# A change to a kernel

A Trainium2 kernel in raw Bass. Each change is traced through the code before it is run; then its result is given, and at the end why.

## The inputs

From the reference program:

~~~python
D_MODEL = 1024
BATCH = 1
SEQ = 256
DEPTH = 2
DEC_BATCH = 8
DEC_SEQ = 4
PAST_LEN = 2048
PAGE_SIZE = 128
N_A_LAYERS = DEPTH // 2
N_B_LAYERS = DEPTH - N_A_LAYERS
N_DENSE = (DEPTH + 1) // 2
N_MOE = DEPTH // 2
RW_HEAD_DIM = 64
RW_HEADS = D_MODEL // RW_HEAD_DIM
RW_LORA_DECAY = 64
RW_LORA_ICLR = 64
RW_LORA_GATE = 160
RW_GN_EPS = 64e-5
N_HEADS = 16
HEAD_DIM = D_MODEL // N_HEADS
N_KV_HEADS = 4
HEADS_PER_KV = N_HEADS // N_KV_HEADS
N_BRANCH = 3
CMP_BLOCK = 32
CMP_STRIDE = 16
CMP_RATIO = CMP_BLOCK // CMP_STRIDE
CMP_HIDDEN = HEAD_DIM
SLC_BLOCK = 64
SLC_TOP = 16
WINDOW = 512
SLC_QBLOCK = 64
WIN_QBLOCK = 128
ATTN_SCALE = HEAD_DIM ** -0.5
D_FF = 2816
N_EXPERTS = 8
TOP_K = 2
MOE_BLOCK = 128
RMS_EPS = 1e-6
kernel_name = 'rwkv7_yoco_nsa_moe_decode_step'
~~~

The reference program's inputs, by name, type and shape:

~~~text
x_prompt: float32 [1, 256, 1024]
x_sample: float32 [8, 4, 1024]
cache_cmp_kv: float32 [160, 128, 2, 4, 64]
cache_slc_kv: float32 [160, 128, 2, 4, 64]
state_win_kv: float32 [8, 512, 2, 4, 64]
state_wkv: float32 [1, 8, 16, 64, 64]
state_shift: float32 [1, 8, 1024]
page_table: int32 [8, 16]
norm_g: float32 [2, 2, 1024]
rw_mix: float32 [1, 6, 1024]
rw_vec: float32 [1, 7, 1024]
rw_w_rkv: float32 [1, 3, 1024, 1024]
rw_w_o: float32 [1, 1024, 1024]
rw_decay_w1: float32 [1, 1024, 64]
rw_decay_w2: float32 [1, 64, 1024]
rw_iclr_w1: float32 [1, 1024, 64]
rw_iclr_w2: float32 [1, 64, 1024]
rw_gate_w1: float32 [1, 1024, 160]
rw_gate_w2: float32 [1, 160, 1024]
ffn_w_gate: float32 [1, 1024, 2816]
ffn_w_up: float32 [1, 1024, 2816]
ffn_w_down: float32 [1, 2816, 1024]
moe_router: float32 [1, 1024, 8]
moe_w_gate: float32 [1, 8, 1024, 2816]
moe_w_up: float32 [1, 8, 1024, 2816]
moe_w_down: float32 [1, 8, 2816, 1024]
kv_norm_g: float32 [1024]
w_kv: float32 [1024, 1536]
k_norm_g: float32 [3, 64]
cmp_pe: float32 [2, 32, 64]
cmp_w1: float32 [2, 32, 64, 64]
cmp_w2: float32 [2, 64, 64]
w_qg: float32 [1, 1024, 1072]
q_norm_g: float32 [1, 64]
w_o: float32 [1, 1024, 1024]
~~~

## The kernel

This version passes the check below. Parts that the changes do not touch are left out, as marked.

~~~python
import math
from contextlib import ExitStack
import concourse.bass as bass
from concourse import mybir
ALU = mybir.AluOpType
ACT = mybir.ActivationFunctionType
F32 = mybir.dt.float32
I32 = mybir.dt.int32
AX = mybir.AxisListType.X
P = 128
D = 1024
DC = D // P
NP = 256
NB, DS = 8, 4
NS = NB * DS
NT = NP + NS
HD = 64
NH = D // HD
# ... lines 19 to 36 left out
    def __init__(self, eng, sem, value=0):
        self.eng, self.sem, self.value = eng, sem, value
# ... lines 39 to 50 left out
    def sb(self, name, shape, dt=F32, side="left"):
        return self.ctx.enter_context(self.nc.sbuf_tensor(f"{self.name}.{name}", shape, dt, side=side))
    def bank(self, name, shape=(P, 512)):
        return self.ctx.enter_context(self.nc.psum_tensor(f"{self.name}.{name}", list(shape), F32))
    def sem(self, name):
        sem = self.ctx.enter_context(self.nc.semaphore(f"{self.name}.{name}"))
        self.ctx.callback(self.nc.gpsimd.sem_clear, sem)
        return sem
    def block(self):
        return self.ctx.enter_context(self.nc.Block())
def stage_load(nc, G, io):
    with Scope(nc, "load") as s:
        xr = s.sb("x_rows", [P, 3, D])
# ... lines 64 to 133 left out
def stage_norm(nc, G, name, gamma, xn, ahead, work, bank, keep=None):
    with Scope(nc, name) as s:
# ... lines 136 to 143 left out
        def _(act):
# ... lines 145 to 147 left out
            nc.scalar.activation(std, ss, ACT.Sqrt, scale=1.0 / D, bias=G.eps[:, 0:1]).then_inc(rooted, 1)
# ... lines 149 to 162 left out
def stage_rwkv_in(nc, G, R, io, idle):
    with Scope(nc, "rin") as s:
# ... lines 165 to 167 left out
        big = s.sb("w_rkv", [P, 2, DC, D])
        w1 = {"w": s.sb("dw1", [P, DC, 64]), "a": s.sb("aw1", [P, DC, 64]), "g": s.sb("gw1", [P, DC, 160])}
        w2 = {"w": s.sb("dw2", [64, D]), "a": s.sb("aw2", [64, D]), "g": s.sb("gw2", [P, D])}
        g2b = R.v[0:32].rearrange("p c t -> p (c t)")[:, 0:D]
        mid = R.r[:, 0:4, :]
        lastrow = s.sb("shift_cols", [P, DC, 9])
        shrows = idle[0:9].rearrange("p c t -> p (c t)")[:, 0:D]
# ... lines 175 to 189 left out
        done, evac = s.sem("group_done"), s.sem("group_copied")
        cols, shdma, const = s.sem("shift_cols"), s.sem("shift_out"), s.sem("const_step")
        ORDER = ("w", "a", "g", "r", "k", "v")
        READ = {"w": 3, "a": 12, "g": 22, "r": 38, "k": 46, "v": 54}
        MIX = {"r": 0, "w": 1, "k": 2, "v": 3, "a": 4, "g": 5}
        with nc.Block() as block:
# ... lines 196 to 234 left out
            def _(sp):
                sp.wait_ge(done, READ["r"])
# ... lines 237 to 242 left out
            def _(dve):
# ... lines 244 to 254 left out
                for n, name in enumerate(ORDER):
                    if n >= 2:
                        dve.wait_ge(done, READ[ORDER[n - 2]])
# ... lines 258 to 264 left out
            def _(pe):
# ... lines 266 to 271 left out
                def first(n, name, lo, m):
# ... lines 273 to 276 left out
                    last.then_inc(done, 1)
                pe.wait_ge(small_in, 7 * 16)
                pe.wait_ge(cols, 1)
                for half in range(2):
# ... lines 281 to 283 left out
                    last.then_inc(done, 1)
                for n, name in enumerate(("w", "a", "g")):
# ... lines 286 to 292 left out
                    for c in range(DC):
# ... lines 294 to 301 left out
                        last.then_inc(done, 1)
                for n, name in ((3, "r"), (4, "k"), (5, "v")):
                    pe.wait_ge(mixed, n + 1)
                    pe.wait_ge(rkv_in[(n - 3) % 2], 16 * (1 + (n == 5)))
                    for c in range(DC):
# ... lines 307 to 310 left out
                        last.then_inc(done, 1)
            @block.scalar
            def _(act):
                g = [0]
                def group():
                    g[0] += 1
                    act.wait_ge(done, g[0])
# ... lines 318 to 340 left out
def stage_derive(nc, G, R, W):
    with Scope(nc, "der") as s:
        X = s.sb("work", [P, 4, DC, NT])
# ... lines 344 to 347 left out
        rows = X[0:NS].rearrange("p a c t -> p (a c t)")[:, 0:6 * D].rearrange("p (i d) -> p i d", i=6)
# ... lines 349 to 351 left out
        done, evac = s.sem("group_done"), s.sem("group_copied")
        summed, diffd, exp1, exp2, exp3, expd = (s.sem(n) for n in ("cumulated", "cum_before", "exp1", "exp2", "exp3", "decay"))
        scaled = s.sem("scaled")
        W.rows = rows
        NV = NP // CH
        with nc.Block() as block:
            @block.vector
            def _(dve):
# ... lines 360 to 386 left out
                for c in range(DC):
                    dve.wait_ge(done, 2 * c + 1)
                    nc.vector.tensor_tensor(kk[:, c, :], kk[:, c, :], bank[(2 * c + 2) % 8][:, 0:NT], ALU.mult).then_inc(evac, 1)
                    dve.wait_ge(done, 2 * c + 2)
# ... lines 391 to 410 left out
            def _(act):
# ... lines 412 to 423 left out
                for dst in (W.vt, W.bht, W.kht):
                    for p in range(2):
                        for half in range(2):
                            g += 1
                            act.wait_ge(done, g)
                            nc.scalar.copy(dst[:, p, 512 * half:512 * half + 512], bank[(g + 1) % 8][:, :]).then_inc(evac, 1)
                for i in range(6):
                    for half in range(2):
                        g += 1
                        act.wait_ge(done, g)
                        nc.scalar.copy(rows[:, i, 512 * half:512 * half + 512], bank[(g + 1) % 8][0:NS, :]).then_inc(evac, 1)
            @block.tensor
            def _(pe):
# ... lines 437 to 448 left out
                for c in range(DC):
                    for i in (1, 2):
                        if g >= 6:
                            pe.wait_ge(evac, g - 5 if g < 8 else g - 7)
                        nc.tensor.matmul(bank[(g + 2) % 8][:, 0:NT], G.to_head[:, c, :], hs[:, i, :],
                                         start=True, stop=True).then_inc(done, 1)
                        g += 1
                pe.wait_ge(scaled, 1)
                for src in (R.v, x1, x4):
                    for p in range(2):
                        for half in range(2):
                            pe.wait_ge(evac, g - 7)
                            for c in range(4):
                                last = nc.tensor.transpose(bank[(g + 2) % 8][:, P * c:P * c + P],
                                                           src[:, 4 * half + c, P * p:P * p + P], G.ident[:, :])
                            last.then_inc(done, 1)
                            g += 1
                pe.wait_ge(expd, 1)
                for src in (R.r, R.sg, R.k, R.v, kk, b):
                    for half in range(2):
                        pe.wait_ge(evac, g - 7)
                        for c in range(4):
                            last = nc.tensor.transpose(bank[(g + 2) % 8][0:NS, P * c:P * c + P],
                                                       src[:, 4 * half + c, NP:NT], G.ident[:, :])
                        last.then_inc(done, 1)
                        g += 1
SQ = HD // 4
SAMPLE_OPS = 2 * 9 * 2 * DS
PER_LEVEL = 7
def side_uses():
    uses = {}
    def use(*names):
        for name in names:
            uses[name] = len(uses)
    for y in range(2):
        use(("fill", 0, y, 0), ("fill", 0, y, 1))
    use(("abar", 0), ("z", 0))
    for m in range(4):
        if m:
            use(("h1", m - 1, 0), ("h1", m - 1, 1), ("y2", m - 1), ("m1", m - 1, 0), ("m1", m - 1, 1), ("m2", m - 1, 0), ("m2", m - 1, 1))
        if m < 3:
            for y in range(2):
                use(("fill", m + 1, y, 0), ("fill", m + 1, y, 1))
        if m == 2:
            use(("s", 1, 0), ("s", 1, 1))
        if m == 2:
            use(("y", 1, 0), ("y", 1, 1))
        use(("g", m, 0), ("g", m, 1))
        if m < 3:
            use(("abar", m + 1), ("z", m + 1))
    use(("h1", 3, 0), ("h1", 3, 1), ("y2", 3), ("m1", 3, 0), ("m1", 3, 1), ("m2", 3, 0), ("m2", 3, 1))
    for ch in (2, 3):
        use(("s", ch, 0), ("s", ch, 1), ("y", ch, 0), ("y", ch, 1))
    return uses
def stage_wkv(nc, G, R, W, io, outer):
    W.y, W.ys = outer.sb("y", [P, 2, D]), outer.sb("y_sample", [P, DS, HD])
    with Scope(nc, "wkv") as s:
        M1, M2 = s.sb("m1", [P, 2, DC, HD]), s.sb("m2", [P, 2, DC, HD])
        Sab, S1 = s.sb("state", [P, 2, DC, HD]), s.sb("state_decayed", [P, DC, HD])
        Gt = s.sb("g", [P, 4, 2, 2, HD])
        tt, T, U = s.sb("inv_t", [P, 2, 8, CH]), s.sb("inv", [P, 2, 4, CH]), s.sb("u", [P, 2, 4, CH])
        AZ = s.sb("a_and_z", [P, 8, 2, HD])
        tmp, sav = s.sb("outer", [P, 2, SQ, HD]), s.sb("sa_sample", [P, 2, SQ])
        M, Ss = s.sb("products", [P, 2, 8, 4, CH]), s.sb("state_sample", [P, HD, HD], side="right")
        so = W.kht[0:HD, 0]
        u_bank, t_bank, tt_bank, side = ([s.bank(f"{n}{i}") for i in range(2)] for n in ("u", "t", "tt", "side"))
        uses = side_uses()
        side_mm, side_free = s.sem("side_products"), [s.sem(f"side_free{i}") for i in range(2)]
        first, u_mm, um, t_mm, t_ev, tt_mm, tt_ev = (s.sem(n) for n in (
            "first_level", "u_products", "u_masked", "inv_products", "inv_copied", "inv_t_products", "inv_t_copied"))
        dchain, sampled, s_ready = s.sem("dve_step"), s.sem("sample_ops"), s.sem("state_ready")
        st_mm, st_ev, st_in, st_out = s.sem("state_turned"), s.sem("state_copied"), s.sem("state_in"), W.st_out
        tile = lambda p: slice(P * p, P * p + P)
        chunks = tuple(slice(CH * j, CH * j + CH) for j in range(2))
        state = lambda ch: M2[:, 0] if ch == 1 else Sab[:, ch % 2]
        def side_of(key):
            return side[uses[key] % 2]
        def filled(eng, key):
            eng.wait_ge(side_mm, uses[key] + 1)
        def emptied(eng, key):
            eng.wait_ge(side_free[uses[key] % 2], uses[key] // 2 + 1)
        def reserve(pe, key):
            if uses[key] >= 2:
                pe.wait_ge(side_free[uses[key] % 2], uses[key] // 2)
        def free(ins, key):
            ins.then_inc(side_free[uses[key] % 2], 1)
        with nc.Block() as block:
            @block.tensor
            def _(pe):
                def fill(m, y):
                    for q in range(2):
                        reserve(pe, ("fill", m, y, q))
                    for n, src in enumerate((W.kt, W.bt)):
                        for cc in range(2):
                            for q in range(2):
                                for j in range(2):
                                    f, c = slice(HD * q, HD * q + HD), 4 * (m % 2) + 2 * y + cc
                                    ts = slice(P * (m // 2) + CH * j, P * (m // 2) + CH * j + CH)
                                    at = 256 * cc + P * n
                                    o = side_of(("fill", m, y, q))[chunks[j], at:at + P].rearrange("s (a t) -> s a t", a=2)
                                    last = nc.tensor.matmul(o, src[f, c, ts], W.ar[f, c, :, ts], start=True, stop=True)
                                if n == 1 and cc == 1:
                                    last.then_inc(side_mm, 1)
                def abar(m):
                    key = ("abar", m)
                    reserve(pe, key)
                    for i in range(4):
                        last = nc.tensor.transpose(side_of(key)[:, P * i:P * i + P], W.ar[:, 4 * (m % 2) + i, 0, tile(m // 2)],
# ... lines 557 to 611 left out
                def read_state(m):
                    for j in range(2):
                        reserve(pe, ("h1", m, j))
                    for st in range(2):
                        emptied(pe, ("g", m, st))
                    for c in range(4):
                        for j, r in enumerate(chunks):
                            for q in range(2):
                                o = side_of(("h1", m, j))[HD * q:HD * q + HD, CH * c:CH * c + CH]
                                last = nc.tensor.matmul(o, Gt[r, c, 0, q, :], M[r, m % 2, 2 * c + q, 3, :], start=True, stop=True)
                            if c == 3:
                                last.then_inc(side_mm, 1)
# ... lines 624 to 683 left out
                for m in range(4):
                    for l in range(1, 6):
                        for st in range(2):
                            residue(m, l, st)
                        if m and l == 1:
                            read_state(m - 1)
                            own_output(m - 1)
                        if m and l == 2:
                            state_map(m - 1, 0)
                            state_map(m - 1, 1)
                        if m and l == 3:
                            state_add(m - 1, 0)
                            state_add(m - 1, 1)
                        for st in range(2):
                            deepen(m, l, st)
                        if m < 3 and l in (3, 4):
                            fill(m + 1, l - 3)
                        if m == 2 and l == 4:
                            state_step(1)
                        if m == 2 and l == 5:
                            state_output(1)
                    if m < 3:
                        first_inverse(m + 1, 0)
                    inverse_times(m, 0)
                    if m < 3:
                        first_inverse(m + 1, 1)
                    inverse_times(m, 1)
                    if m < 3:
                        abar(m + 1)
                        z(m + 1)
                read_state(3)
                own_output(3)
                for j in range(2):
                    state_map(3, j)
                for j in range(2):
                    state_add(3, j)
                for ch in (2, 3):
                    state_step(ch)
                    state_output(ch)
                pe.wait_ge(s_ready, 3)
                for c in range(DC):
                    last = nc.tensor.transpose(t_bank[c // 4][0:HD, P * (c % 4):P * (c % 4) + P], state(4)[:, c, :], G.ident[:, :])
                last.then_inc(st_mm, 1)
            @block.vector
            def _(dve):
                step = Chain(dve, dchain)
                four = lambda m: m.unsqueeze(1).to_broadcast([P, 4, CH])
                over_k = lambda i, t: W.sv[:, i, t, :].unsqueeze(1).to_broadcast([P, SQ, HD])
                over_v = lambda ap: ap.unsqueeze(2).to_broadcast([P, SQ, HD])
                op = nc.vector.tensor_tensor
                def sample(n):
                    pair, k, x = n // 18, n % 18 // 2, n % 2
                    t, vs = pair // 2, slice(SQ * (2 * (pair % 2) + x), SQ * (2 * (pair % 2) + x) + SQ)
# ... lines 737 to 743 stand in the diff
                        last = op(o, S, over_k(4, t), ALU.mult)
                    elif k == 1:
                        last = nc.vector.reduce_sum(sav[:, x, :], o, axis=AX)
                    elif k == 2:
                        last = op(S, S, over_k(1, t), ALU.mult)
                    elif k == 3:
                        last = op(o, over_v(sav[:, x, :]), over_k(5, t), ALU.mult)
                    elif k == 4:
                        last = op(S, S, o, ALU.subtract)
                    elif k == 5:
                        last = op(o, over_v(W.sv[:, 3, t, vs]), over_k(2, t), ALU.mult)
                    elif k == 6:
                        last = op(S, S, o, ALU.add)
                    elif k == 7:
                        last = op(o, S, over_k(0, t), ALU.mult)
                    else:
                        last = nc.vector.reduce_sum(W.ys[:, t, vs], o, axis=AX)
                    last.then_inc(sampled, 1)
                def mask_products(m, y):
                    for q in range(2):
                        key = ("fill", m, y, q)
                        filled(dve, key)
                        free(op(M[:, m % 2, 4 * y + q:4 * y + 4:2], side_of(key)[:, :].rearrange("p (i a t) -> p i a t", i=2, a=4),
                                G.mask4[:, :, 0:CH].unsqueeze(1).to_broadcast([P, 2, 4, CH]), ALU.mult), key)
                def start_inverse(m, st):
                    at = M[:, m % 2, 4 * st:4 * st + 4, 2, :]
                    for q in range(2):
                        emptied(dve, ("fill", m, st, q))
                    step(op(at, at, four(G.level[:, 6, 0:CH]), ALU.add))
                    op(tt[:, m % 2, 4 * st:4 * st + 4, :], at, four(G.level[:, 0, 0:CH]), ALU.mult).then_inc(first, 1)
                def mask_residue(m, l, st):
                    dve.wait_ge(u_mm, 10 * m + 2 * (l - 1) + st + 1)
                    op(U[:, st], u_bank[st][:, 0:4 * CH].rearrange("p (h t) -> p h t", h=4), four(G.level[:, l, 0:CH]),
                       ALU.mult).then_inc(um, 1)
                def read_state(m):
                    for j in range(2):
                        key, lo = ("h1", m, j), P * (m // 2) + CH * j
                        filled(dve, key)
                        r = W.ar[:, 4 * (m % 2):4 * (m % 2) + 4, 1, lo:lo + CH]
                        free(op(r, r, side_of(key)[:, 0:4 * CH].rearrange("p (c t) -> p c t", c=4), ALU.add), key)
                def state_step(ch):
                    for m in (2 * (ch // 2), 2 * (ch // 2) + 1):
                        for j in range(2):
                            emptied(dve, ("m2", m, j))
                    if ch > 1:
                        dve.wait_ge(s_ready, ch - 1)
                    step(op(S1[:, :, :], state(ch), W.wc[:, :, ch].unsqueeze(2).to_broadcast([P, DC, HD]), ALU.mult))
                    step(op(S1[:, :, :], S1[:, :, :], M2[:, ch % 2], ALU.add))
                    for q in range(2):
                        key, f = ("s", ch, q), slice(HD * q, HD * q + HD)
                        filled(dve, key)
                        last = op(state(ch + 1)[f], S1[f], side_of(key)[f, :].rearrange("p (c v) -> p c v", c=DC), ALU.add)
                        free(last, key)
                    emptied(dve, ("s", ch, 1))
                    emptied(dve, ("s", ch, 0))
                    dve.sem_inc(s_ready, 1)
                def state_output(ch):
                    rows = slice(CH * (ch % 2), CH * (ch % 2) + CH)
                    for m in (2 * (ch // 2), 2 * (ch // 2) + 1):
                        emptied(dve, ("y2", m))
                    for q in range(2):
                        key = ("y", ch, q)
                        filled(dve, key)
                        y = W.y[rows, ch // 2, :].rearrange("t (c q v) -> t c q v", q=2, v=HD)[:, :, q, :]
                        free(op(y, y, side_of(key)[rows, :].rearrange("t (c v) -> t c v", c=DC), ALU.add), key)
# ... lines 809 to 814 stand in the diff
                            mask_residue(m, l, st)
                        if m and l == 1:
# ... lines 817 to 833 stand in the diff
            @block.scalar
            def _(act):
                def copy_inverse(m, l, st):
                    n = 10 * m + 2 * l + st + 1
                    act.wait_ge(t_mm, n)
                    nc.scalar.copy(T[:, st].rearrange("p h t -> p (h t)"), t_bank[st][:, 0:4 * CH]).then_inc(t_ev, 1)
                def copy_inverse_t(m, l, st):
                    n = 10 * m + 2 * (l - 1) + st + 1
                    act.wait_ge(tt_mm, n)
                    nc.scalar.copy(tt[:, m % 2, 4 * st:4 * st + 4, :].rearrange("p h t -> p (h t)"),
                                   tt_bank[st][:, 0:4 * CH]).then_inc(tt_ev, 1)
                def copy_side(key, dst, src):
                    filled(act, key)
                    free(nc.scalar.copy(dst, src), key)
                def abar_and_z(m):
                    by_head = lambda key: side_of(key)[:, :].rearrange("p (h f) -> p h f", f=HD)
                    copy_side(("abar", m), AZ[:, :, 0, :], by_head(("abar", m)))
# ... lines 851 to 857 stand in the diff
                def own_output(m):
                    key = ("y2", m)
                    copy_side(key, W.y[:, m // 2, 512 * (m % 2):512 * (m % 2) + 512], side_of(key)[:, :])
                def diagonal(key, dst, m, j):
                    filled(act, key)
                    for q in range(2):
                        f = slice(HD * q, HD * q + HD)
                        src = side_of(key)[f, :].rearrange("p (c q v) -> p c q v", c=4, q=2)[:, :, q, :]
                        last = nc.scalar.copy(dst[f, j, 4 * (m % 2):4 * (m % 2) + 4, :], src)
                    free(last, key)
                abar_and_z(0)
                for st in range(2):
                    copy_inverse(0, 0, st)
                for m in range(4):
                    for l in range(1, 6):
                        if m and l == 1:
                            own_output(m - 1)
                        if m and l == 2:
                            for j in range(2):
                                diagonal(("m1", m - 1, j), M1, m - 1, j)
                        if m and l == 3:
                            for j in range(2):
                                diagonal(("m2", m - 1, j), M2, m - 1, j)
                        for st in range(2):
                            if l < 5:
                                copy_inverse(m, l, st)
                            copy_inverse_t(m, l, st)
                    if m < 3:
                        for st in range(2):
                            copy_inverse(m + 1, 0, st)
                    inverse_times(m)
                    if m < 3:
                        abar_and_z(m + 1)
                own_output(3)
                for j in range(2):
                    diagonal(("m1", 3, j), M1, 3, j)
                for j in range(2):
                    diagonal(("m2", 3, j), M2, 3, j)
                act.wait_ge(st_mm, 1)
                for half in range(2):
                    nc.scalar.copy(so[:, 512 * half:512 * half + 512], t_bank[half][0:HD, :]).then_inc(st_ev, 1)
# ... lines 899 to 908 stand in the diff
                sp.wait_ge(sampled, SAMPLE_OPS)
                sp.dma_start(io["wkv_sample"][0].rearrange("b h v k -> (b h) v k"), Ss[:, :, :]).then_inc(st_out, 16)
def stage_rwkv_out(nc, G, R, W, io):
    with Scope(nc, "rout") as s:
        wo = s.sb("wo", [P, DC, D])
        ysq, yq = s.sb("y_sq", [P, 2 * NH + DS, HD]), s.sb("stats", [P, 4, 2 * NH + DS])
        rows, z = s.sb("y_rows", [NS, D]), s.sb("z", [P, DC, NT])
        bank = [s.bank(f"b{i}") for i in range(8)]
        wo_in, dchain, centred, squared = s.sem("wo_in"), s.sem("dve_step"), s.sem("centred"), s.sem("squared")
        var, rooted, normed, spread = s.sem("var"), s.sem("rooted"), s.sem("normed"), s.sem("rows_in")
        turned, zr, mm, ev = s.sem("turned"), s.sem("z_ready"), s.sem("products"), s.sem("added")
        y3 = W.y[:, :, :].rearrange("p a (h d) -> p (a h) d", d=HD)
        n1 = 2 * NH
        with nc.Block() as block:
            @block.sync
            def _(sp):
                sp.dma_start(wo[:, :, :], io["rw_w_o"][0].rearrange("(c p) n -> p c n", p=P)).then_inc(wo_in, 16)
                sp.wait_ge(normed, 1)
                for t in range(DS):
                    sp.dma_start(rows[t:NS:DS, :].rearrange("b (h d) -> b h d", d=HD), W.ys[:, t, :]).then_inc(spread, 16)
                sp.wait_ge(W.st_out, 32)
            @block.vector
            def _(dve):
                step = Chain(dve, dchain)
                nc.vector.reduce_sum(yq[:, 0, 0:n1], y3, axis=AX)
                step(nc.vector.reduce_sum(yq[:, 0, n1:], W.ys[:, :, :], axis=AX))
                step(nc.vector.tensor_scalar(yq[:, 1, :], yq[:, 0, :], 1.0 / HD, None, ALU.mult))
                nc.vector.tensor_tensor(y3, y3, yq[:, 1, 0:n1].unsqueeze(2).to_broadcast([P, n1, HD]), ALU.subtract)
                nc.vector.tensor_tensor(W.ys[:, :, :], W.ys[:, :, :], yq[:, 1, n1:].unsqueeze(2).to_broadcast([P, DS, HD]),
                                        ALU.subtract).then_inc(centred, 1)
                dve.wait_ge(squared, 1)
                nc.vector.reduce_sum(yq[:, 2, :], ysq[:, :, :], axis=AX).then_inc(var, 1)
                dve.wait_ge(rooted, 1)
                step(nc.vector.reciprocal(yq[:, 0, :], yq[:, 3, :]))
                nc.vector.tensor_tensor(y3, y3, yq[:, 0, 0:n1].unsqueeze(2).to_broadcast([P, n1, HD]), ALU.mult)
                nc.vector.tensor_tensor(W.ys[:, :, :], W.ys[:, :, :], yq[:, 0, n1:].unsqueeze(2).to_broadcast([P, DS, HD]),
                                        ALU.mult).then_inc(normed, 1)
                for n in range(5):
                    dve.wait_ge(turned, n + 1)
                    for c in range(4 if n < 4 else DC):
                        cc, p = (4 * (n % 2) + c, n // 2) if n < 4 else (c, 2)
                        w = P if n < 4 else NS
                        last = nc.vector.tensor_scalar(z[:, cc, P * p:P * p + w], bank[n][:, w * c:w * c + w],
                                                       G.pv[:, V_LNW + cc:V_LNW + cc + 1], G.pv[:, V_LNB + cc:V_LNB + cc + 1],
                                                       ALU.mult, ALU.add)
                step(last)
                step(nc.vector.tensor_tensor(z[:, :, :], z[:, :, :], W.bonus[:, :, :], ALU.add))
                nc.vector.tensor_tensor(z[:, :, :], z[:, :, :], R.g[:, :, :], ALU.mult).then_inc(zr, 1)
                for c in range(DC):
                    dve.wait_ge(mm, c + 1)
                    nc.vector.tensor_tensor(G.h[:, c, :], G.h[:, c, :], bank[c % 8][:, 0:NT], ALU.add).then_inc(ev, 1)
            @block.scalar
            def _(act):
                act.wait_ge(centred, 1)
                nc.scalar.activation(ysq[:, 0:n1, :], y3, ACT.Square)
                nc.scalar.activation(ysq[:, n1:, :], W.ys[:, :, :], ACT.Square).then_inc(squared, 1)
# ... lines 965 to 967 left out
            def _(pe):
# ... lines 969 to 974 left out
                pe.wait_ge(spread, 16 * DS)
# ... lines 976 to 992 left out
def stage_ffn(nc, G, io):
    with Scope(nc, "ffn") as s:
# ... lines 995 to 997 left out
        W = s.sb("w", [P, RING, 2 * DC * GW])
# ... lines 999 to 1007 left out
        size = lambda n: 2 * DC * GW if n < NG else count(n - NG) * D
# ... lines 1009 to 1013 left out
        def load(sp, n):
# ... lines 1015 to 1019 left out
            else:
                r = P * ROWS * (n - NG)
                for i in range(2):
                    h = count(n - NG) // 2
                    sp.dma_start(slot.rearrange("p (k n) -> p k n", n=D)[:, h * i:h * i + h],
# ... lines 1025 to 1027 left out
        with nc.Block() as block:
# ... lines 1029 to 1034 left out
            def _(pe):
# ... lines 1036 to 1050 left out
                for j in range(ND):
                    n = NG + j
                    pe.wait_ge(ready, n + 1)
                    hi, lo = (t[:, 0:size(n)].rearrange("p (k n) -> p k n", n=D) for t in (WH[:, n % 2], WL[:, n % 2]))
# ... lines 1055 to 1118 left out
def stage_kv(nc, G, K, io):
    with Scope(nc, "kv") as s:
# ... lines 1121 to 1126 left out
        mm, ev, sqr, ss, root, inv, spread, normed = (s.sem(n) for n in (
            "products", "copied", "squared", "sums", "rooted", "inverted", "spread", "normed"))
# ... lines 1129 to 1138 left out
        with nc.Block() as block:
# ... lines 1140 to 1171 left out
            def _(pe):
# ... lines 1173 to 1187 left out
                for i in range(4):
                    nc.tensor.matmul(bank[i][:, 0:NT], G.to_head[0:8, i, :], hs[:, 1, :], start=True, stop=True).then_inc(spread, 1)
# ... lines 1190 to 1217 left out
            def _(dve):
# ... lines 1219 to 1229 left out
                for i, j in enumerate(ks):
                    dve.wait_ge(spread, i + 1)
# ... lines 1232 to 1494 left out
def stage_query(nc, G, K, Q, io):
    with Scope(nc, "qry") as s:
# ... lines 1497 to 1503 left out
        mm, ev, sqr, ss, root, inv, spread, normed = (s.sem(n) for n in (
            "products", "copied", "squared", "sums", "rooted", "inverted", "spread", "normed"))
# ... lines 1506 to 1508 left out
        def ahead(sp):
            for k in range(DC // 2, DC):
                load_query(sp, io, k, w(k), w_in[1])
            sp.dma_start(wgt[:, :, :], io["w_qg"][0, :, D:D + 48].rearrange("(k p) n -> p k n", p=P)).then_inc(g_in, 16)
        with nc.Block() as block:
# ... lines 1514 to 1517 left out
            def _(pe):
# ... lines 1519 to 1538 left out
                for c in range(DC):
                    if c < 2:
                        pe.wait_ge(ev, DC + 1)
                    nc.tensor.matmul(bank[c][:, 0:NT], G.to_head[:, c, :], hs[:, 1, :], start=True, stop=True).then_inc(spread, 1)
# ... lines 1543 to 1588 left out
            def _(dve):
# ... lines 1590 to 1595 left out
                for c in range(DC):
                    dve.wait_ge(spread, c + 1)
# ... lines 1598 to 1608 left out
def stage_select(nc, G, K, Q, io):
    ROWS = 4 * 4 * DS
    with Scope(nc, "sel") as s:
# ... lines 1612 to 1614 left out
        pt, work, top = s.sb("p_t", [NCMP, 4, P]), s.sb("work", [P, NBLK]), s.sb("top", [P, 8])
        score, chosen = s.sb("score", [P, NBLK]), s.sb("chosen", [P, NBLK - 1])
        bank = [s.bank(f"b{i}") for i in range(8)]
        pstep, dstep, made, spread, sc, nm, ex = (s.sem(n) for n in (
            "pool_step", "dve_step", "made", "spread", "scores", "max_ready", "exps"))
        pn, turned, ptr, imp, cho, rows_mm, pv = (s.sem(n) for n in (
            "p_normed", "turned", "p_t_ready", "importance", "chosen", "mask_rows", "pv"))
        with nc.Block() as block:
# ... lines 1623 to 1645 left out
            def _(pe):
# ... lines 1647 to 1655 left out
                nc.tensor.matmul(bank[3][:, 0:256], tcol[:, :], t4[:, 512:768], start=True, stop=True).then_inc(spread, 1)
# ... lines 1657 to 1686 left out
            def _(dve):
# ... lines 1688 to 1699 left out
                dve.wait_ge(spread, 1)
# ... lines 1701 to 1729 left out
def turn_groups():
    table, done = {}, [0, 0]
    def add(*name, vector):
        done[vector] += 1
        table[name] = (len(table) % 3, vector, done[vector])
# ... lines 1735 to 1744 left out
def w_o_view(K):
    return K.third[:, :].rearrange("p (k n) -> p k n", n=D)
# ... lines 1747 to 1759 left out
        ring, S = [s.bank(f"turned{i}") for i in range(3)], [s.bank(f"scores{i}") for i in range(3)]
# ... lines 1761 to 2027 left out
        sa, sb, turn_bank = ([s.bank(f"{n}{i}") for i in range(2)] for n in ("late", "early", "turned"))
# ... lines 2029 to 2192 left out
def stage_route(nc, G, M, io):
    with Scope(nc, "route") as s:
# ... lines 2195 to 2199 left out
        before = s.sb("before", [P, P])
        some = s.sb("some_more", [1, 1])
        more, acc = s.sb("more_blocks", [1, 2 * NE]), s.sb("blocks_so_far", [1, 2, 2 * NE])
        tok_i, row_i, zero = s.sb("token_numbers", [P, 3], I32), s.sb("token_row", [P, NT], I32), s.sb("zero_row", [1, D])
# ... lines 2204 to 2331 left out
def load_unit(sp, M, io, unit, n):
# ... lines 2333 to 2340 left out
    else:
        for q in range(GW // P):
            sp.dma_start(raw[:, D * q:D * q + D], io["moe_w_down"][0, e, GW * g + P * q:GW * g + P * q + P, :]) \
                .then_inc(arrived, 16)
def stage_moe(nc, G, M, io):
    with Scope(nc, "moe") as s:
# ... lines 2347 to 2349 left out
        wd_hi, wd_lo = (s.sb(n, [P, 2, PAIR, D], F32R) for n in ("w_down_hi", "w_down_lo"))
        xe_hi, xe_lo = s.sb("x_block_hi", [P, 2, DC, P], F32R), s.sb("x_block_lo", [P, 2, DC, P], F32R)
        y = s.sb("y_block", [P, D])
# ... lines 2353 to 2356 left out
        xrow = s.sb("block_rows", [P, D])
# ... lines 2358 to 2361 left out
        gu, silu, hid, turned, ht_high, ht, used, y_ready, spread, added = (s.sem(n) for n in (
            "gate_up", "silu", "hidden", "hidden_turned", "hidden_t_high", "hidden_t_ready", "groups_used", "y_ready",
            "spread", "added"))
        raw_gu = lambda t, x: M.raw[:, units["gu", t, x] % RAW].rearrange("p (k n) -> p k n", n=2 * GW)
        raw_d = lambda t: M.raw[:, units["down", t] % RAW].rearrange("p (q n) -> p q n", n=D)
        def wait_raw(eng, n):
            eng.wait_ge(M.raw_in[n % RAW], 32 * (n // RAW + 1))
        with nc.Block() as block:
# ... lines 2370 to 2388 left out
            def _(pe):
# ... lines 2390 to 2440 left out
                def scatter(e, c):
# ... lines 2442 to 2447 left out
                    nc.tensor.matmul(bank[6 + c % 2][:, 0:NT], y[:, P * c:P * c + P], selt[:, :], start=True, stop=True).then_inc(spread, 1)
# ... lines 2449 to 2473 left out
            def _(act):
# ... lines 2475 to 2496 left out
                def outputs(e):
                    act.wait_ge(used, NG * (e + 1))
                    if e:
                        act.wait_ge(spread, DC * e)
# ... lines 2501 to 2528 left out
            def _(dve):
# ... lines 2530 to 2540 left out
                def sel_t(e):
                    if e:
                        dve.wait_ge(spread, DC * e)
# ... lines 2544 to 2562 left out
                def add(e, c):
                    dve.wait_ge(spread, DC * e + c + 1)
# ... lines 2565 to 2601 left out
def stage_moe_more(nc, G, M, io):
    with Scope(nc, "more") as s:
        RGU, RD, PAIR = 3, 2, GW // P
        wgu, wd = s.sb("w_gate_up", [P, RGU, DC, 2 * GW]), s.sb("w_down", [P, RD, PAIR, D])
        wgu_hi, wgu_lo = (s.sb(n, [P, 2, DC, 2 * GW], F32R) for n in ("w_gate_up_hi", "w_gate_up_lo"))
        wd_hi, wd_lo = (s.sb(n, [P, 2, PAIR, D], F32R) for n in ("w_down_hi", "w_down_lo"))
        xe_hi, xe_lo = s.sb("x_block_hi", [P, DC, P], F32R), s.sb("x_block_lo", [P, DC, P], F32R)
        y = s.sb("y_block", [P, D])
# ... lines 2610 to 2617 left out
        gu, silu, hid, turned, ht_high, ht, used, y_ready, spread, added = (s.sem(n) for n in (
            "gate_up", "silu", "hidden", "hidden_turned", "hidden_t_high", "hidden_t_ready", "groups_used", "y_ready",
            "spread", "added"))
# ... lines 2621 to 2636 left out
        with nc.Block() as block:
# ... lines 2638 to 2658 left out
            def _(pe):
# ... lines 2660 to 2679 left out
                def body(e, blk, n):
# ... lines 2681 to 2710 left out
                    for c in range(DC):
# ... lines 2712 to 2715 left out
                        nc.tensor.matmul(bank[6 + c % 2][:, 0:NT], y[:, P * c:P * c + P], selt[:, :], start=True, stop=True).then_inc(spread, 1)
                pe.sem_inc(used, NG)
                pe.sem_inc(gu, NG)
                for sem in (gathered, sel_turned, turned, spread):
# ... lines 2720 to 2722 left out
            def _(act):
# ... lines 2724 to 2735 left out
                def body(e, blk, n):
# ... lines 2737 to 2752 left out
                    act.wait_ge(spread, 1 + DC * n)
# ... lines 2754 to 2758 left out
            def _(dve):
# ... lines 2760 to 2770 left out
                def body(e, blk, n):
# ... lines 2772 to 2787 left out
                    dve.wait_ge(spread, 1 + DC * n)
# ... lines 2789 to 2801 left out
                    for c in range(DC):
                        dve.wait_ge(spread, 1 + DC * n + c + 1)
# ... lines 2804 to 2809 left out
def stage_store(nc, G, io):
    with Scope(nc, "store") as s:
        rows = s.sb("rows", [P, 3, D])
        bank = [s.bank(f"b{i}") for i in range(6)]
        turned, ev_a, ev_v, out = s.sem("turned"), s.sem("copied_act"), s.sem("copied_dve"), s.sem("y_out")
        with nc.Block() as block:
# ... lines 2816 to 2822 left out
                    last.then_inc(turned, 1)
            def copy(n, f):
                t, m = n // 2, P if n < 4 else NS
                return f(rows[0:m, t, 512 * (n % 2):512 * (n % 2) + 512], bank[n][0:m, :])
            @block.vector
            def _(dve):
                for n in range(0, 6, 2):
                    dve.wait_ge(turned, n + 1)
                    copy(n, nc.vector.tensor_copy).then_inc(ev_v, 1)
            @block.scalar
            def _(act):
                for n in range(1, 6, 2):
                    act.wait_ge(turned, n + 1)
                    copy(n, nc.scalar.copy).then_inc(ev_a, 1)
            @block.sync
            def _(sp):
                for t in range(3):
                    sp.wait_ge(ev_v, t + 1)
                    sp.wait_ge(ev_a, t + 1)
                    if t < 2:
                        sp.dma_start(io["y_prompt"][0, P * t:P * t + P, :], rows[:, t, :]).then_inc(out, 16)
                    else:
                        sp.dma_start(io["y_sample"].rearrange("b t d -> (b t) d"), rows[0:NS, 2, :]).then_inc(out, 16)
                sp.wait_ge(out, 48)
INS = ["x_prompt", "x_sample", "cache_cmp_kv", "cache_slc_kv", "state_win_kv", "state_wkv", "state_shift", "page_table",
       "norm_g", "rw_mix", "rw_vec", "rw_w_rkv", "rw_w_o", "rw_decay_w1", "rw_decay_w2", "rw_iclr_w1", "rw_iclr_w2",
       "rw_gate_w1", "rw_gate_w2", "ffn_w_gate", "ffn_w_up", "ffn_w_down", "moe_router", "moe_w_gate", "moe_w_up",
       "moe_w_down", "kv_norm_g", "w_kv", "k_norm_g", "cmp_pe", "cmp_w1", "cmp_w2", "w_qg", "q_norm_g", "w_o"]
OUTS = [("y_prompt", (1, NP, D)), ("y_sample", (NB, DS, D)),
        ("cmp_kv_prompt", (1, NP, 2, 4, 64)), ("cmp_kv_sample", (NB, DS, 2, 4, 64)),
        ("slc_kv_prompt", (1, NP, 2, 4, 64)), ("slc_kv_sample", (NB, DS, 2, 4, 64)),
        ("win_kv_prompt", (1, NP, 2, 4, 64)), ("win_kv_sample", (NB, 512, 2, 4, 64)),
        ("wkv_prompt", (1, 1, NH, 64, 64)), ("wkv_sample", (1, NB, NH, 64, 64)),
        ("shift_prompt", (1, 1, D)), ("shift_sample", (1, NB, D))]
class Bag:
    pass
def build(nc, io):
    with Scope(nc, "g") as s:
        G = Bag()
        G.h = s.sb("h", [P, DC, NT])
        G.ident, G.ones, G.blk = (s.sb(n, [P, P]) for n in ("ident", "ones", "blk"))
        G.eps, G.gneps = s.sb("eps", [P, 1]), s.sb("gneps", [P, 1])
        G.pv = s.sb("pv", [P, NCOL])
        G.pages, G.pages_in = s.sb("pages", [P, NB], I32), s.sem("pages_in")
        with Scope(nc, "heads") as hd:
            G.head_of, G.to_head = hd.sb("head_of", [P, DC, NH], side="right"), hd.sb("to_head", [NH, DC, P], side="right")
            with Scope(nc, "masks") as s0:
                G.mask4 = s0.sb("mask_products", [P, 4, P], side="right")
                G.level = s0.sb("level", [P, 7, P], side="right")
                stage_load(nc, G, io)
# ... lines 2873 to 2879 stand in the diff
                        W.ar, W.bt, W.kt = r.sb("ar", [P, DC, 2, NP]), r.sb("bt", [P, DC, NP]), r.sb("kt", [P, DC, NP])
                        W.vt, W.bht, W.kht = (r.sb(n, [P, 2, D]) for n in ("vt", "bht", "kht"))
                        W.wc, W.sv = r.sb("wc", [P, DC, NP // CH]), r.sb("sv", [P, 6, DS, HD])
                        stage_derive(nc, G, R, W)
                    stage_wkv(nc, G, R, W, io, r)
                    stage_rwkv_out(nc, G, R, W, io)
            stage_ffn(nc, G, io)
            with Scope(nc, "nsa") as n:
                K, Q = Bag(), Bag()
                K.win_out = n.sem("win_out")
                K.vn, K.kt = n.sb("v_rows", [P, 3, 2, 2 * P]), n.sb("k_t", [P, 4, NT])
                K.idx, K.rstd = n.sb("cache_rows", [P, NB], I32), n.sb("rstd", [P, NT])
                Q.o, Q.gs = n.sb("o", [P, DC, NT]), n.sb("gate_smp", [P, 3, DC, NS])
                Q.q2 = n.sb("q2", [P, 2 * NB, 32])
                Q.mask_slc, Q.mask_win, Q.mask_new = n.sb("mask_slc", [P, NB, 32]), n.sb("mask_win", [P, 256]), n.sb("mask_new", [P, NB, 32])
                with Scope(nc, "cp") as c:
                    K.kc, K.vc = c.sb("k_cmp", [P, NSEQ, 2, P]), c.sb("v_cmp", [P, NSEQ, 2 * P])
                    K.wq_or_rows, K.wq_in = c.sb("w_q", [P, 3 * 3 * 512]), c.sem("w_q_in")
                    K.wq = K.wq_or_rows[:, 0:DC // 2 * DC * P].rearrange("p (k j n) -> p k j n", k=DC // 2, j=DC)
                    with Scope(nc, "cw") as w:
                        K.w1, K.w2, K.per = w.sb("w1", [P, 2, SUB // 2, 2, HD]), w.sb("w2", [P, 2, P]), w.sb("pe_rows", [2 * SUB, P])
                        K.zeroed, K.cmp_in = w.sem("zeroed"), w.sem("compress_weights_in")
                        K.Z0, K.zc_in, K.kv_out = w.sb("rows", [P, RW]), [w.sem(f"cache_rows_in{i}") for i in range(2)], w.sem("kv_out")
                        stage_kv(nc, G, K, io)
                        stage_compress(nc, G, K, io)
                    Q.q, Q.gates, Q.covers = c.sb("q", [P, DC, NT]), c.sb("gates", [48, NT]), c.sb("covers", [P, NBLK])
                    Q.mask_a, Q.mask_b = c.sb("mask_a", [P, 512]), c.sb("mask_b", [P, 288])
                    Q.gp = c.sb("gate_prm", [P, 3, DC, NP])
                    stage_query(nc, G, K, Q, io)
                    stage_select(nc, G, K, Q, io)
                    K.Z, K.z_in = n.sb("rows_ab", [P, 2, RW], side="right"), [n.sem(f"rows_in{i}") for i in range(3)]
                    stage_prompt(nc, G, K, Q, io)
                K.third, K.wo_in = n.sb("rows_c", [P, RW]), [n.sem(f"w_o_in{i}") for i in range(2)]
                stage_sample(nc, G, K, Q, io)
                stage_attn_out(nc, G, K, Q, io)
        with Scope(nc, "m") as m:
            M = Bag()
            M.xt, M.gate, M.slots = m.sb("x_rows", [P, 3, D]), m.sb("gate", [P, NE, 3]), m.sb("slot_row", [P, P])
            M.slot = m.sb("slot_in_block", [P, TAU * NE, 3])
            M.tok_gate, M.token_row = m.sb("token_and_gate", [P, NE, 3, 2]), m.sb("token_row", [P, NT])
            M.rows = nc.dram_tensor("normed_rows", [NT + 1, D], F32).ap()
            M.more, M.order = m.sb("runs", [1, 2 * NE + 1], I32), m.sb("blocks_before", [1, 2 * NE], I32)
            with Scope(nc, "mw") as w:
                M.raw, M.raw_in = w.sb("raw", [P, RAW, HALF * 2 * GW]), [w.sem(f"raw_in{i}") for i in range(RAW)]
                stage_route(nc, G, M, io)
                stage_moe(nc, G, M, io)
            stage_moe_more(nc, G, M, io)
        stage_store(nc, G, io)
def kernel(**inputs):
    import numpy as _np
    import concourse.bacc as _bacc
    from concourse.bass_utils import run_bass_kernel_spmd as _run
    nc = _bacc.Bacc("TRN2", target_bir_lowering=False, num_devices=1)
    arrays, io = {}, {}
    for name in INS:
        a = _np.ascontiguousarray(inputs[name])
# ... lines 2936 to 2942 left out
~~~

## The check

Each version is built for the chip and then run in the instruction-level simulator with its race detector on. The run must end, and the outputs must be finite and agree with the reference within bounds. A version can fail by a data race, a semaphore race, a deadlock, NaN or inf, wrong values, a read of memory that it has not written, or a refusal by the build. The simulator fills memory that was never written with NaN and refuses most reads of bytes that still belong to an earlier tile. The race detector takes semaphore waits and drains, with what follows from them, as order. Queue order serves between TensorE's matmuls and transposes, except in the row-tile case below; on another engine it does not order a compute instruction's write after an earlier compute instruction's read, whatever the distance. It also counts as data races, when nothing orders them, two engines on one PSUM bank and 32-partition quadrant, reads included; two matmuls from different row tiles of one tiling mode into one bank and quadrant; and two Pool instructions in which different Q7 cores both read or both write the same 16 partitions, the cores being counted from each operand's start partition. A wait on an engine's compute instruction covers its earlier compute instructions. Most reads of SBUF or PSUM bytes last written under another tensor's name are refused, padding included.

## Change 1, to the kernel above

~~~diff
--- before.py
+++ after.py
@@ -737,7 +737,8 @@
                     S, o = Ss[:, vs, :], tmp[:, x]
                     if n == 0:
                         dve.wait_ge(st_in, 16)
-                        dve.wait_ge(W.spread, 16 * 6 * DS)
+                    if n % (2 * 2 * 9) == 0:
+                        dve.wait_ge(W.spread[t], 16 * 6)
                     if n >= 2:
                         dve.wait_ge(sampled, n - 1)
                     if k == 0:
@@ -809,6 +810,7 @@
                 for st in range(2):
                     mask_products(0, st)
                     start_inverse(0, st)
+                done = 0
                 for m in range(4):
                     for l in range(1, 6):
                         for st in range(2):
@@ -817,17 +819,18 @@
                             read_state(m - 1)
                         if m < 3 and l in (4, 5):
                             start_inverse(m + 1, l - 4)
-                        for n in range(PER_LEVEL):
-                            sample(PER_LEVEL * (5 * m + l - 1) + n)
+                        for n in range(PER_LEVEL if m < 3 else PER_LEVEL - 1):
+                            sample(done)
+                            done += 1
                         if m < 3 and l in (3, 4):
                             mask_products(m + 1, l - 3)
                         if m == 2 and l == 4:
                             state_step(1)
                         if m == 2 and l == 5:
                             state_output(1)
-                for n in range(20 * PER_LEVEL, SAMPLE_OPS):
+                read_state(3)
+                for n in range(done, SAMPLE_OPS):
                     sample(n)
-                read_state(3)
                 for ch in (2, 3):
                     state_step(ch)
                     state_output(ch)
@@ -851,7 +854,8 @@
                     copy_side(("z", m), AZ[:, :, 1, :], by_head(("z", m)))
                 def inverse_times(m):
                     if m == 0:
-                        act.wait_ge(W.spread, 16 * 6 * DS)
+                        for t in range(DS):
+                            act.wait_ge(W.spread[t], 16 * 6)
                     for st in range(2):
                         key = ("g", m, st)
                         copy_side(key, Gt[:, 2 * st:2 * st + 2].rearrange("p c k q f -> p (c k q f)"), side_of(key)[:, :])
@@ -899,10 +903,10 @@
             @block.sync
             def _(sp):
                 sp.dma_start(Ss[:, :, :], io["state_wkv"][0].rearrange("b h v k -> (b h) v k")).then_inc(st_in, 16)
-                for i in range(6):
-                    for t in range(DS):
+                for t in range(DS):
+                    for i in range(6):
                         sp.dma_start(W.sv[:, i, t, :], W.rows[t:NS:DS, i, :].rearrange("b (h d) -> b h d", d=HD)) \
-                            .then_inc(W.spread, 16)
+                            .then_inc(W.spread[t], 16)
                 sp.wait_ge(st_ev, 2)
                 sp.dma_start(io["wkv_prompt"][0, 0].rearrange("h v k -> v h k"),
                              so.rearrange("v (h k) -> v h k", k=HD)).then_inc(st_out, 16)
@@ -2873,7 +2877,7 @@
                 with Scope(nc, "rw") as r:
                     R, W = Bag(), Bag()
                     R.g, W.bonus = r.sb("g", [P, DC, NT]), r.sb("bonus", [P, DC, NT])
-                    W.spread, W.st_out = r.sem("samples_spread"), r.sem("state_out")
+                    W.spread, W.st_out = [r.sem(f"samples_spread{t}") for t in range(DS)], r.sem("state_out")
                     with Scope(nc, "ri") as ri:
                         R.r, R.k, R.v, R.sg, R.a = (ri.sb(n, [P, DC, NT], side="right") for n in ("r", "k", "v", "sg", "a"))
                         stage_rwkv_in(nc, G, R, io, W.bonus)
~~~

### Trace

1. Hunks in order.
 - Vector `sample`: the wait on `W.spread` for 16 * 6 * DS = 384 becomes, at n = 0, 36, 72, 108, a wait on `W.spread[t]` for 96.
 - Vector main loop: a running count `done`; seven samples per level for m < 3, six for m = 3.
 - Vector tail: `read_state(3)` moves ahead of the remaining samples, which start at `done`.
 - Scalar `inverse_times(0)`: four waits of 96 replace one of 384.
 - Sync: the loops over i and t are exchanged; each DMA increments `W.spread[t]`.
 - `build`: `W.spread` becomes a list of four semaphores.

2. Sample numbering. `SAMPLE_OPS` = 2 * 9 * 2 * 4 = 144. With `pair = n // 18` and `t = pair // 2`, t is 0 for n 0..35, 1 for 36..71, 2 for 72..107, 3 for 108..143. The new wait at n % 36 == 0 therefore falls on the first operation of each t. Levels: 15 * 7 = 105, then 5 * 6 = 30, so `done` = 135 after the loop, and the tail runs 135..143. Each n runs once and in order, so `dve.wait_ge(sampled, n - 1)` keeps its meaning.

3. Semaphore counts. Sync issues for each t six DMAs, i = 0..5, each adding 16: `W.spread[t]` ends at 96, and every waiter asks for 96, the full total. No partial count is waited for, so the DMA page's warning about two DMAs in flight sharing one semaphore does not bite. The semaphores live in scope `r`, as the single one did. `stage_rwkv_out` names its own `spread`, unrelated. This part closes.

4. Does sample t read only what `W.spread[t]` covers? Its reads are `over_k(i, t)`, that is `W.sv[:, i, t, :]`, for i = 4, 1, 5, 2, 0, and `W.sv[:, 3, t, vs]`. All carry the same t and are written by the six DMAs of that t. The read side closes.

5. Did the old 384 wait protect more than those reads? The Scalar wait before `Gt` is written suggests that wkv buffers lie over the DMA source. `W.rows = rows` is a view of `X` in scope `der`: `X[0:NS]`, the first 6 * D floats, 24576 bytes on partitions 0..31. `X` is the first tensor of `der`, on the left side. Left allocations of scope `r` up to there are `R.g`, `W.bonus` and then `W.ar` to `W.sv`; scope `ri` holds its R tensors on the right. After `der` closes, `W.y` and `W.ys` are the next left allocations, made by `outer.sb`, so `W.y` starts where `X` started.

6. Byte offsets from that base, per partition:
 - `W.y` 2 * 1024 * 4 = 8192: 0..8192
 - `W.ys` 4 * 64 * 4 = 1024: 8192..9216
 - M1 4096: ..13312; M2 4096: ..17408
 - `Sab` 4096: ..21504; `S1` 2048: ..23552
 - `Gt` 4 * 2 * 2 * 64 * 4 = 4096: ..27648

 `rows` ends at 24576, inside `Gt`. That matches the Scalar wait placed just before `Gt` is first written. `tt`, `T`, `U`, `AZ`, `tmp` and `sav` lie above 27648, clear of `rows`.

7. Which Vector writes touch 0..24576, and after what wait? The first is k = 8: `nc.vector.reduce_sum(W.ys[:, t, vs], o, axis=AX)`. For t = 0, n = 16 has k = 16 // 2 = 8, x = 0, vs = 0..16. It writes bytes 8192..8256 on all 128 partitions. `rows[:, 2, :]` occupies 8192..12288 on partitions 0..31. The DMA with i = 2 for t = 1 reads `W.rows[1:32:4, 2, :]`, partitions 1, 5, ..., 29, the same bytes. Those for t = 2 and t = 3 read partitions 2, 6, ... and 3, 7, ... of that range.

8. Is n = 16 ordered after those reads? In the loop n 0..6 run at m = 0, l = 1, n 7..13 at l = 2, n 14..20 at l = 3. By n = 16 Vector has waited for `st_in`, for `W.spread[0]` at 96, for `sampled`, and for `first`-level and `u_mm` products. `W.spread[1]` is waited for only at n = 36. `st_in` belongs to the state load, an earlier DMA. `W.spread[0]` full counts only the six DMAs of t = 0, which Sync issues first, so it says nothing of t = 1.

9. Can order come by way of Scalar? Its four waits stand in `inverse_times(0)`, after its l = 1..5 loop for m = 0. Nothing that Vector has waited on by l = 3 can follow that point: the `u_mm` count for m = 0, l = 3 is at most 2 * 2 + 1 + 1 = 6, and those products come before PE's `inverse_times(0, 0)`. PE lines 624 to 683 are left out, but neither remaining use of `W.spread` in the diff is on PE, and an unchanged PE wait would be handed a list. No edge exists. The write at n = 16 and the DMA reads of `rows` for t = 1, 2, 3 are unordered: a write after read between Vector and a DMA queue. Before the change the 384 wait at n = 0 closed exactly this.

10. Later writes over `rows`. `own_output(0)`, `diagonal` and `Gt` on Scalar follow all four waits on Scalar's own queue. `state_step(1)` on Vector writes `S1` and `Sab`/`M2` after `emptied(dve, ("m2", ...))`, whose increments come from Scalar copies behind those waits. These are covered. The k = 8 writes for t = 0, n = 16, 17, 34, 35, are the exposed ones; n = 34, 35 fall in level l = 5 of m = 0, still before `inverse_times(0)`.

11. The moved `read_state(3)`. It waits for ("h1", 3, j), which PE fills after ("g", 3, st) is emptied by Scalar; no printed wait there needs a sample. `side_uses` is untouched, and Vector's order among side keys is the same. It frees PE earlier and leaves no cycle.

12. Weighing. The exchanged loops, the counts and the moved read are sound. The split wait covers the data that a sample reads but not the aliased `rows` bytes that its output overwrites. In a run the 24 small DMAs may well have finished in time, so values would come out right; the race detector judges by order, which is absent on every schedule. The forecast is a data race on SBUF between the `W.ys` write at n = 16 and the spread DMAs for t = 1..3.

Verdict before the run: it fails with a data race (chance of passing: 6 in 100).

### Result

The version failed with a data race.

~~~text
RaceCondition: Single-core race (core 0)
WRITE(rw.y_sample) without proper synchronization with prior op READ(der.work) that updates rw.samples_spread1 to 48, but this WRITE only waited on rw.samples_spread1 >= 0. The prior op is SDMA packets on HWDGE queue of SP (qSPDynamicHW) engines 0,1,2,3,4,5,6,7 (#31 on engine 0).
Prior Instruction I-3975 :  SP DMACopy out=[dt.float32@rw.sv_set+576:[[1536, 128], [1, 1], [1, 64]]] in=[dt.float32@der.work_set+11264:[[36864, 8], [64, 16], [1, 64]]] queue=qSPDynamicHW mode=Copy oob_is_err=True cce_op=AluOpType.bypass single_packet=False ant_dge_precooked=False  update:S[rw.samples_spread1]+=16
Current Instruction I-3246 : DVE TensorReduce wait:S[wkv.sample_ops]>=15 out=[dt.float32@rw.y_sample_set:[[256, 128], [1, 16]]] in=[dt.float32@wkv.outer_set:[[2048, 128], [64, 16], [1, 64]]] op=AluOpType.add axis=AxisListType.X  update:S[wkv.sample_ops]++1
~~~

## Trying a fix

Steps 5 to 8 found this: `rw.y_sample`, written by the TensorReduce at n = 16 (`sample_ops` >= 15), overlies `der.work`, still read by a t = 1 DMA (`samples_spread1` to 48). Vector needs the other three totals before that first `W.ys` write, not before n = 0.

~~~diff
--- before.py
+++ after.py
@@ -740,4 +740,7 @@
                     if n % (2 * 2 * 9) == 0:
                         dve.wait_ge(W.spread[t], 16 * 6)
+                    if n == 16:
+                        for later in range(1, DS):
+                            dve.wait_ge(W.spread[later], 16 * 6)
                     if n >= 2:
                         dve.wait_ge(sampled, n - 1)
~~~

Operations 0 to 15 write only `Ss`, `tmp` and `sav`, clear of `rows`. From n = 16 Vector has all four full totals, so every `W.ys` write follows every spread read. The waits at 36, 72 and 108 become redundant but harmless. Sync issues those DMAs without waiting on Vector, so no cycle arises, and no space is added. What remains is a fault in left-out lines that the first one hid. Chance of passing: 93 in 100.

The patched version passed the check.

The run confirms that Vector's waits for the other three totals before n = 16 remove the race, and no second fault showed; the patched version was not run on a chip. The patch cures the fault. It gives up part of the split's lead on Vector: operations 0 to 15 still need `W.spread[0]` alone, while 16 to 34 now wait for all four; from 35 on they already followed all four, through Scalar and PE. No run tested the moved `read_state(3)` or the six-sample levels alone.

## Why change 1 failed

The deciding rule is the Trainium skill's page on DMA: only the full semaphore count shows that a DMA is done. Before the change, Vector's wait for all 384 before n = 0 put every read of `rows` ahead of every sample's write. A chip could copy sample results into `W.sv`; this was not run.

The trace in hindsight. Steps 7 and 8 decided it, and they hold on that pair.

False steps:
- Step 10, "n = 34, 35 fall in level l = 5 of m = 0": l = 5 takes n = 28..34, and n = 35 is the first sample of m = 1, l = 1. It follows `read_state(0)`, whose `h1` products PE issues after ("g", 0, st) is emptied behind Scalar's four waits, so 35 was already covered. The exposed ones were 16, 17 and 34.
- Step 10, "writes `S1` and `Sab`/`M2`": `state_step(1)` writes `S1` and `state(2)`, which is `Sab[:, 0]`; it only reads `M2`.
- Step 8, "for ... `first`-level": in the printed lines Vector only increments `first`; for the filled products it waits on `side_mm`.

Step 9 leaned partly on left-out PE lines; the message confirms the missing edge.

To carry over. When one wait for a whole set of DMAs is split into waits per part, check not only what each part delivers but whether any write made before the last part's wait lands on the source bytes the remaining DMAs still read, including tensors allocated over a closed scope.
